# A change to a kernel

A Trainium2 kernel in raw Bass. Each change is traced through the code before it is run; then its result is given, and at the end why.

## The inputs

From the reference program:

~~~python
D_MODEL = 1024
BATCH = 1
SEQ = 512
DEPTH = 2
GRID_W = 64
CTX_LEN = 256
HEAD_DIM = 64
NA_HEADS = 4
NA_ROWS = 8
NA_COLS = 16
MLA_HEADS = 4
MLA_Q_LORA = 256
MLA_KV_LORA = 192
MLA_NOPE = 64
MLA_ROPE = 32
MLA_V = 64
SG_GROUPS = 4
SG_CHUNK = 128
SG_WIDTH = 256
GQA_HEADS = 4
GQA_KV_HEADS = 2
N_BRANCH = 4
BRANCH_WIDTH = 256
FFN_DIM = 2816
CONV_WIDTH = 3
Q_BLOCK = 128
ROPE_THETA = 10000.0
EPS = 1e-6
NEG_INF = -1e30
NA_IN = 3 * NA_HEADS * HEAD_DIM
MLA_IN = MLA_Q_LORA + MLA_KV_LORA + MLA_ROPE
SG_IN = 2 * SG_WIDTH
GQA_IN = (GQA_HEADS + 2 * GQA_KV_HEADS) * HEAD_DIM
IN_WIDTH = NA_IN + MLA_IN + SG_IN + GQA_IN
kernel_name = "hybrid_natten_mla_gmlp_gqa_diffusion_block"
~~~

The reference program's inputs, by name, type and shape:

~~~text
x: float32 [1, 512, 1024]
c: float32 [1, 1024]
ctx: float32 [1, 256, 1024]
c_ctx: float32 [1024]
w_ada: float32 [2, 1024, 6144]
b_ada: float32 [2, 6144]
w_in: float32 [2, 1024, 2272]
na_q_norm: float32 [2, 64]
na_k_norm: float32 [2, 64]
na_rpb: float32 [2, 4, 15, 31]
mla_cq_norm: float32 [2, 256]
mla_ckv_norm: float32 [2, 192]
mla_w_uq: float32 [2, 256, 384]
mla_w_ukv: float32 [2, 192, 512]
mla_q_norm: float32 [2, 96]
mla_k_norm: float32 [2, 96]
sg_v_norm: float32 [2, 256]
sg_w_s: float32 [2, 4, 128, 128]
sg_b_s: float32 [2, 4, 128]
gqa_q_norm: float32 [2, 64]
gqa_k_norm: float32 [2, 64]
w_branch: float32 [2, 4, 256, 1024]
w_gate: float32 [2, 4, 1024, 1024]
b_gate: float32 [2, 4, 1024]
w_out: float32 [2, 1024, 1024]
w_up: float32 [2, 1024, 5632]
conv_w: float32 [2, 3, 5632]
conv_b: float32 [2, 5632]
w_down: float32 [2, 2816, 1024]
~~~

## The kernel

This version passes the check below. Parts that the changes do not touch are left out, as marked.

~~~python
from contextlib import ExitStack
import concourse.bass as bass
from concourse import mybir
F32 = mybir.dt.float32
F32R = mybir.dt.float32r
ALU = mybir.AluOpType
ACT = mybir.ActivationFunctionType
AX = mybir.AxisListType
P = 128
D = 1024
KT = D // P
SEQ, CTX = 512, 256
T = SEQ + CTX
# ... lines 14 to 16 left out
NHEAD = 4
# ... lines 18 to 23 left out
NAW = 896
# ... lines 25 to 50 left out
scores s_cross s_tab s_top s_max s_exp s_rinv s_tr s_pt s_pu s_pv s_out s_mul s_hi s_lo
# ... lines 52 to 64 left out
def mod_tiles(l):
    return (ADA_T, 2) if l < DEPTH - 1 else (ADA_T - ADA_1, 1)
def segs(w):
    return [(0, SEQ), (SEQ, CTX)] if w == T else [(0, SEQ)]
def halves(w):
    return [(SEQ, CTX), (0, SEQ)] if w == T else [(0, SEQ // 2), (SEQ // 2, SEQ // 2)]
def stream(s0):
    return 1 if s0 >= SEQ else 0
class Unit:
    def __init__(self, kind, pair, heads, q0, keys, table):
        self.kind, self.pair, self.heads, self.q0, self.keys, self.table = kind, pair, heads, q0, keys, table
        self.n = sum(n for _, n in keys)
        self.groups = [(a, min(a + 4, 2 * self.n // P)) for a in range(0, 2 * self.n // P, 4)]
        self.stores = 2 if kind == "gs" else 1
    def column(self, c):
        for k0, n in self.keys:
            if c < n:
                return k0 + c, n - c
            c -= n
def units(l):
    out = []
    for kind in ("mla", "gs", "na"):
        for p, heads in enumerate(((0, 3), (1, 2)) if kind == "gs" else ((0, 1), (2, 3))):
            for j in range(SEQ // P):
                if kind == "na":
                    k0, n, tc = NA_WIN[j]
                    out.append(Unit(kind, p, heads, j * P, [(SEQ, CTX), (k0, n)], tc))
                else:
                    out.append(Unit(kind, p, heads, j * P, [(0, T)], None))
            if width(l) == T:
                for j in range(CTX // P):
                    out.append(Unit(kind, p, heads, SEQ + j * P, [(SEQ, CTX)], None))
    return out
def units_until(kind, l):
    return max(u for u, x in enumerate(units(l)) if x.kind == kind) + 1
def stores_before(us, u):
# ... lines 101 to 106 stand in the diff
    return sum(on_dve(x, g) == dve for x in us[:u] for g in range(len(x.groups)))
def bank_turns(us):
    turns = []
    for u, x in enumerate(us):
        turns += [("tr", u, g) for g in range(len(x.groups))]
        if u:
            turns.append(("out", u - 1, 0))
    return turns + [("out", len(us) - 1, 0)]
class Tile:
    def __init__(self, name, visit, w, last=True, rows=P):
        self.name, self.visit, self.w, self.last, self.rows = name, visit, w, last, rows
def in_tiles(l):
    w = width(l)
    return [Tile("ckv0", 0, T), Tile("ckv1", 1, T, rows=96), Tile("gk", 2, T), Tile("cq0", 3, w), Tile("cq1", 4, w),
            Tile("gq0", 5, w), Tile("gq1", 6, w), Tile("uk0", 7, T, last=False), Tile("uk1", 7, T), Tile("nk0", 8, T),
            Tile("nk1", 9, T), Tile("uq0", 12, w, last=False), Tile("uq1", 12, w), Tile("nq0", 13, w),
            Tile("nq1", 14, w), Tile("uq2", 15, w, last=False), Tile("uq3", 15, w)]
def turn(t):
    return t if t <= 10 else t + 2
NV_TURNS = (11, 12)
class Item:
    def __init__(self, to, src, rows, w, gain, idx=0, rope=None, z=None):
        self.to, self.src, self.rows, self.w, self.gain, self.idx, self.rope = to, src, rows, w, gain, idx, rope
        self.z = len(src) if z is None else z
def items(l):
    w = width(l)
    at = {x.name: t for t, x in enumerate(in_tiles(l))}
    def mk(h):
        return Item("mk", [(at["uk%d" % h], 0, P, M_64)], (0, P), T, C_MK2, 2 * h, z=2)
    def mq(h):
        return Item("mq", [(at["uq%d" % h], 0, P, M_MLA)], (0, P), w, C_MQ, h, rope=2)
    def gq(t):
        return Item("gq", [(at["gq%d" % t], 0, P, M_64)], (0, P), w, C_GQ, t, rope=0)
    def nq(t):
        return Item("nq", [(at["nq%d" % t], 0, P, M_64)], (0, P), w, C_NAQ, t, z=len(segs(w)))
    def nk(t):
        return Item("nk", [(at["nk%d" % t], 0, P, M_64)], (0, P), T, C_NAK, t, z=2)
    return [Item("ckv", [(at["ckv0"], 0, P, M_192), (at["ckv1"], 0, HD, M_192)], (0, P), T, C_CKV),
            Item("kr", [(at["ckv1"], 64, 96, M_MLA)], (64, 96), T, C_MK, rope=2),
            Item("gk", [(at["gk"], 0, P, M_64)], (0, P), T, C_GK, 0, rope=0),
            Item("cq", [(at["cq0"], 0, P, M_256), (at["cq1"], 0, P, M_256)], (0, P), w, C_CQ),
            gq(0), gq(1), mk(0), mk(1), nk(0), nk(1), mq(0), mq(1), nq(0), nq(1), mq(2), mq(3)]
def events():
    g, s = (lambda t: ("gemm", t)), (lambda i: ("stat", i))
    return [g(0), g(1), s(0), g(2), s(1), g(3), s(2), g(4), s(3), g(5), s(4), g(6), g(7), g(8), s(5), s(6), g(9),
            s(7), g(10), s(8), s(9), ("values", 0), g(11), g(12), s(10), s(11), g(13), s(12), g(14), g(15), g(16),
            s(13), s(14), ("gates", 0), s(15)]
def z_after(its, i):
    return sum(x.z for x in its[:i + 1])
def last_item(its, t):
    return max(i for i, x in enumerate(its) if any(src[0] == t for src in x.src))
def in_counts(l):
    its = items(l)
    n_rope = sum(i.rope is not None for i in its)
    return dict(sq=sum(len(i.src) for i in its), ss=len(its), y0=len(its), y_sq=len(its), newton=2 * len(its),
                in_raw=len(in_tiles(l)), in_zn=sum(i.z for i in its), in_hi=4, in_lo=4, rope_shuf=n_rope,
                rope_step=3 * n_rope, kr_copy=3, sub_gemm=3, nv_copy=4, nv_tr=2, nv_store=2, tok_copy=3, sg_u=2, sg_act=1,
                sg_sq=width(l) // P, sg_y0=1, sg_step=4, sg_vn=width(l) // P, sg_mix=2, sg_add=2, sg_o=2, sg_hi=2,
                sg_lo=2)
# ... lines 166 to 172 stand in the diff
    return dict(sq=KT + 2, sq_sum=KT - 1, out_half=2, ss=2, y0=2, y_sq=2, newton=4, norm_u=2 * KT, norm_hi=2 * KT,
                norm_lo=2 * KT)
def first_norm_counts():
    return dict(sq=KT, y0=1, y_sq=1, newton=2, norm_u=2 * KT, norm_hi=2 * KT, norm_lo=2 * KT)
FIRST_LOADS = (("scale", 0), ("scale", 1), ("x", 0), ("scale", 2), ("x", 1), ("scale", 3), ("x", 2), ("scale", 4),
               ("x", 3), ("scale", 5), ("scale", 6), ("scale", 7), ("shift", 0), ("w", 0), ("shift", 1), ("w", 1),
               ("shift", 2), ("shift", 3), ("shift", 4), ("shift", 5), ("shift", 6), ("shift", 7))
SHIFT_BATCHES = ((0, 2), (2, 4), (4, 8))
def shift_batch(j):
    return next(b for b, (j0, j1) in enumerate(SHIFT_BATCHES) if j < j1)
E7_BEHIND = {T: 4, SEQ: 2}
SPLIT_BEHIND = {T: 1, SEQ: 0}
MERGE_COUNTS = dict(sub_gemm=3 * KT, br_copy=NBR * KT, gate_sig=NBR * KT, gate_mul=NBR * KT,
                    gate_add=(NBR - 1) * KT, y_hi=KT, y_lo=KT)
def up_counts(w, n):
    return dict(up_lin=2 * n, up_tap=(2 * len(segs(w)) - 1) * 2 * n, up_conv=2 * n, up_act=n, up_mul=n, up_hi=n,
                up_lo=n)
def hybrid_backbone_kernel(nc, x_in, cc_in, cb_in, w_ada, w_mod, w_all, par, sg_gain, sg_ws, sg_bs, bias_na, mask_na,
                           adab_in, mats_in, rope_in, out):
    x_spill = nc.dram_tensor("x_spill", (P, KT * T), F32, kind="Internal").ap()
    es = ExitStack()
    with es:
        def sb(name, shape, dt=F32):
            return es.enter_context(nc.sbuf_tensor(name, shape, dt))
        def sem(name):
            return es.enter_context(nc.semaphore(name))
        XY = sb("XY", [P, KT * T])
        H_hi, H_lo = sb("H_hi", [P, KT, T], F32R), sb("H_lo", [P, KT, T], F32R)
        f_at = -(-nc.sbuf_base // 32) * 32
        F_hi, F_lo = sb("F_hi", [P, KT, T], F32R), sb("F_lo", [P, KT, T], F32R)
        FA = nc.alloc_sbuf_tensor_at("FA", [P, 2 * KT, T], F32, offset=f_at)
        W_st = sb("W_st", [P, 2, BW])
        W_hi, W_lo = sb("W_hi", [P, 2, BW], F32R), sb("W_lo", [P, 2, BW], F32R)
        RA = sb("RA", [P, 7680])
        TM = sb("TM", [P, 5, T])
        PAR, MOD = sb("PAR", [P, N_PAR]), sb("MOD", [P, 2, ADA_T + ADA_1])
# ... lines 209 to 212 left out
        SM = sb("SM", [P, 64])
        PS = es.enter_context(nc.psum_tensor("PS", [P, 4096], F32))
        X3 = XY[:, :].rearrange("p (k t) -> p k t", k=KT)
        TAB = XY[:, 0:NHEAD * NAW].rearrange("p (h n) -> p h n", h=NHEAD)
# ... lines 217 to 264 left out
        EPSB = SM[:, 63:64]
        def f_store(f, ft, r0, r1, q0, kind):
            if kind == "na" and q0 < SEQ:
                return f[r0:r1, ft, 0:SEQ].rearrange("p (r c) -> p c r", c=GRID_W)[:, q0 // 8:q0 // 8 + 16, :]
            return f[r0:r1, ft, q0:q0 + P]
        def score_set(u, n):
            at = set_at(u)
            return PS[:, at:at + 2 * T].rearrange("p (h t) -> p h t", h=2)[:, :, 0:n]
        def set_at(u):
            return 1536 * ((u + 1) % 2)
        def f_pairs(f, unit, o):
            kind = unit.kind
            if kind == "gs":
                spots = [(HD * (h % 2), HD * (h % 2) + HD, 6 + h // 2) for h in unit.heads]
            else:
                spots = [(0, P, (2 if kind == "mla" else 0) + unit.pair)]
            return [(f_store(f, ft, r0, r1, unit.q0, kind), o_part(o, r0, r1, unit.q0, kind)) for r0, r1, ft in spots]
        def o_part(o, r0, r1, q0, kind):
            o = o[r0:r1, :]
            return o.rearrange("p (c r) -> p c r", r=8) if kind == "na" and q0 < SEQ else o
        def operands(kind, h):
            if kind == "mla":
                return MQ[h][0:MLA_K, :], MK[h][0:MLA_K, :], MV, HD * h
            r = HD * (h % 2)
            if kind == "na":
# ... lines 290 to 303 left out
        S = {n: sem(n) for n in SIGNALS}
# ... lines 305 to 330 left out
        def _(sp):
# ... lines 332 to 349 left out
            for l in range(DEPTH):
                b0 = B_LAYER * l
                for v, stored in enumerate(IN_BLOCKS):
                    if b0 + v >= 2:
                        load(b0 + v, (b0 + v) % 2, B_LAYER_STORED * l + stored)
                for v, stored in enumerate(MERGE_HEAD):
# ... lines 356 to 368 left out
        def _(pool):
            done_rope = [0]
            def rotate(l):
                tt = nc.gpsimd.tensor_tensor
                for it in items(l):
                    if it.rope is None:
                        continue
# ... lines 376 to 383 left out
                    tt(dl, dl, s, ALU.add).then_inc(S["rope_step"], 1)
# ... lines 385 to 401 left out
            for l in range(DEPTH):
# ... lines 403 to 419 left out
                pool.dma_start(TAB, bias_na[l]).then_inc(S["bias_loaded"], 16)
# ... lines 421 to 423 left out
                for h in range(NHEAD):
                    if l == DEPTH - 1:
                        pool.wait_ge(S["scores"], units_done + units_until("gs", l) - 2 + h)
                    nc.gpsimd.tensor_tensor(TAB[:, h, :], TAB[:, h, :], MASK, ALU.add).then_inc(S["mask_step"], 1)
# ... lines 428 to 441 left out
        def _(pe):
# ... lines 443 to 450 left out
            def gemm(pi, w, slot, terms):
                n = len(terms)
                for s0, sn in segs(w)[::-1] if pi % 2 else segs(w):
                    for k, (c, r, m, hi, lo) in enumerate(terms):
                        for q, (x, y) in enumerate(((W_hi, hi), (W_hi, lo), (W_lo, hi))):
# ... lines 456 to 458 left out
            def gemm_k(pi, w, slot, k, n, hi, lo):
                for s0, sn in segs(w):
                    for q, (x, y) in enumerate(((W_hi, hi), (W_hi, lo), (W_lo, hi))):
# ... lines 462 to 464 left out
            def two_early_tiles(w, b, p):
                n_hi, n_lo = base["norm_hi"] - 2 * KT, base["norm_lo"] - 2 * KT
                for h, (s0, sn) in enumerate(halves(w)):
                    lag = KT if h == 0 else 3
                    for step in range(KT + lag):
                        for t, k in ((0, step), (1, step - lag)):
                            if not 0 <= k < KT:
                                continue
# ... lines 473 to 477 left out
                            for q, (x, y) in enumerate(((W_hi, H_hi), (W_hi, H_lo), (W_lo, H_hi))):
# ... lines 479 to 486 left out
            def f_terms(cols, first, rows=(P, P), m=P):
                return [(c, rows[k % 2], m, F_hi[:, first + k, :], F_lo[:, first + k, :]) for k, c in enumerate(cols)]
# ... lines 489 to 512 left out
            def first_norm():
# ... lines 514 to 528 left out
                for step in range(KT + 2):
                    for t, k in ((1, step - 2), (0, step)):
                        if not 0 <= k < KT:
                            continue
# ... lines 533 to 546 left out
            def statistic(its, i):
                it = its[i]
                c = sum(len(x.src) for x in its[:i])
# ... lines 550 to 552 left out
                for s0, sn in segs(it.w):
                    for q, (_, r0, r1, mat) in enumerate(it.src):
# ... lines 555 to 557 left out
            def in_stage(l, ph):
# ... lines 559 to 567 left out
                def part(pi, w, slot, terms, k0, k1):
                    for k in range(k0, k1):
                        c, r, m, hi, lo = terms[k]
                        for s0, sn in segs(w):
                            for q, (x, y) in enumerate(((W_hi, hi), (W_hi, lo), (W_lo, hi))):
# ... lines 573 to 584 left out
                def value_tiles(due):
                    for p in NV_TURNS:
                        free_pair(p)
                    for g in range(2):
                        b = b0 + V_NV + g
                        have_block(b)
                        for m in range(2):
                            for kk in range(4):
                                k = 4 * g + kk
                                c = 256 * kk + P * m
                                for s0, sn in segs(T):
                                    for q, (x, y) in enumerate(((W_hi, H_hi), (W_hi, H_lo), (W_lo, H_hi))):
# ... lines 597 to 601 left out
                def with_statistics(p, x, terms, due):
                    k = 0
                    for n, i in enumerate(due):
# ... lines 605 to 611 left out
                for what, t in events()[2:]:
                    if what == "stat":
                        due.append(t)
                        continue
# ... lines 616 to 633 left out
                def nv_transposes(at, tbs):
                    for n, (tb, m) in enumerate((tb, m) for tb in tbs for m in range(2)):
# ... lines 636 to 668 left out
                for tb in range(6):
                    o = PS[:, 1536 + 256 * tb:1536 + 256 * tb + 256]
                    for k, r in enumerate((P, HD)):
# ... lines 672 to 690 left out
            def attention(l):
                us, turns = units(l), bank_turns(units(l))
                def chunk(u, i, c, n):
                    q, k, *_ = operands(us[u].kind, us[u].heads[i])
# ... lines 695 to 697 left out
                def scores(u):
                    wait(pe, "s_exp", base["s_exp"] + 2 * (u - 1) if u >= 2 else 0)
                    n = us[u].n
                    if us[u].kind == "mla":
# ... lines 702 to 714 left out
                    ins.then_inc(S["scores"], 1)
                def my_bank(*turn):
                    t = turns.index(turn)
                    if t >= 2:
# ... lines 719 to 721 left out
                        else:
                            dve = on_dve(us[u], g)
                            n = copies_before(us, u, dve) + sum(on_dve(us[u], x) == dve for x in range(g + 1))
                            pe.wait_ge(S["s_pu" if dve else "s_pt"], base["s_pu" if dve else "s_pt"] + n)
                    return bank(6 + t % 2)
                def transposes(u, g):
                    first, stop = us[u].groups[g]
                    nk = us[u].n // P
                    pe.wait_ge(S["s_exp"], base["s_exp"] + 2 * u + (2 if stop > nk else 1))
# ... lines 731 to 735 left out
                    ins.then_inc(S["s_tr"], 1)
                def values(u):
                    b = my_bank("out", u, 0)
                    wait(pe, "s_pt", base["s_pt"] + copies_before(us, u + 1, False))
                    wait(pe, "s_pu", base["s_pu"] + copies_before(us, u + 1, True))
                    pe.wait_ge(S["s_rinv"], base["s_rinv"] + u + 1)
                    nk = us[u].n // P
                    for t in range(nk):
                        kt = us[u].column(P * t)[0] // P
                        for i, h in enumerate(us[u].heads):
                            _, _, v, c = operands(us[u].kind, h)
# ... lines 747 to 749 left out
                    for i, h in enumerate(us[u].heads):
                        o0, e = HD * (h % 2), 44 + 2 * (u % 2) + i
                        ins = mm(b[o0:o0 + HD, P:2 * P], SM[:, e:e + 1].to_broadcast([P, HD]), MT[:, M_ID, :],
# ... lines 753 to 755 left out
                pe.wait_ge(S["rope_step"], base["rope_step"] + 3 * sum(x.rope is not None for x in items(l)))
                pe.wait_ge(S["kr_copy"], base["kr_copy"] + 3)
                pe.wait_ge(S["tok_copy"], base["tok_copy"] + 3)
                scores(0)
                pe.wait_ge(S["sg_add"], base["sg_add"] + 1)
                scores(1)
                pe.wait_ge(S["sg_add"], base["sg_add"] + 2)
                for u in range(len(us)):
                    for g in range(len(us[u].groups)):
                        if g == min(2, len(us[u].groups) - 1) and u + 2 < len(us):
                            scores(u + 2)
# ... lines 767 to 772 left out
            def merge(l, ph):
# ... lines 774 to 784 left out
                def body(i, _):
                    for u in range(2):
                        b = b0 + (NBR + 1) * u
                        if first(i) and u == 0:
# ... lines 789 to 794 left out
                            continue
# ... lines 796 to 801 left out
            def out_tiles(w, k_tiles, free, made, pair_read, tail=False):
# ... lines 803 to 815 left out
                def body(i, _):
                    for u in range(2):
                        if first(i):
                            continue
# ... lines 820 to 828 left out
                for h, (s0, sn) in enumerate(halves(w)):
                    for t in (KT - 2, KT - 1):
# ... lines 831 to 833 left out
                        for k in range(k_tiles):
                            for q, (x, y) in enumerate(((W_hi, F_hi), (W_hi, F_lo), (W_lo, F_hi))):
# ... lines 836 to 843 left out
            def ffn(l):
                w = width(l)
                for g, n in enumerate(GROUPS):
# ... lines 847 to 849 left out
                    def body(i, _):
                        for u in range(4):
                            if first(i) and g == 0 and u < 2:
                                continue
# ... lines 854 to 881 left out
        def _(act):
# ... lines 883 to 912 left out
            def load_root_table():
                op(SM[:, 57:58], EPSB, ACT.Abs_reciprocal_sqrt)
            def first_norm():
# ... lines 916 to 929 left out
                for k in range(KT):
                    for h, (s0, sn) in enumerate(halves(T)):
# ... lines 932 to 939 left out
            def in_stage(l, ph):
# ... lines 941 to 944 left out
                def square(t):
                    nonlocal squares
                    for i, (tile, r0, r1, _) in ((i, src) for i, it in enumerate(its) for src in it.src):
                        if tile != t:
                            continue
                        if squares >= 2:
                            users = [m for m, it in enumerate(its) for _ in it.src]
# ... lines 952 to 956 left out
                def compressed_hi(i):
                    nonlocal n_hi
                    for q, (tile, s0, s1, _) in enumerate(its[i].src):
# ... lines 960 to 963 left out
                later = behind_root = None
                for what, t in events():
                    if what == "values":
# ... lines 967 to 974 left out
                        continue
                    if what == "gates":
# ... lines 977 to 980 left out
                        continue
                    if what == "gemm":
# ... lines 983 to 1007 left out
                        if later is not None:
                            compressed_hi(later)
                            later = None
# ... lines 1011 to 1014 left out
                        continue
# ... lines 1016 to 1026 left out
                    if it.to == "cq" and l:
                        later = t
                    elif it.to in ("cq", "ckv"):
                        compressed_hi(t)
                    if behind_root is not None:
                        square(behind_root)
                        used(0, 0, b0 + tiles[behind_root].visit)
                        behind_root = None
                def store_nv(n, tbs):
                    act.wait_ge(S["nv_tr"], base["nv_tr"] + n + 1)
                    op(NV[:, tbs[0]:tbs[1], :].rearrange("p a b -> p (a b)"),
                       PS[:, 3072:3072 + 256 * (tbs[1] - tbs[0])], ACT.Copy).then_inc(S["nv_store"], 1)
                used(0, 0, b0 + V_TOK)
                store_nv(0, (0, 4))
                used(0, 0, b0 + V_TOK + 1)
                used(0, 0, b0 + V_TOK + 2)
                store_nv(1, (4, 6))
                act.wait_ge(S["block_done"], b0 + V_TOK + 4)
                op(GV[:, :, :], BANKS[:, :, 0:P], ACT.Copy).then_inc(S["tok_copy"], 1)
                act.wait_ge(S["in_zn"], base["in_zn"] + z_after(its, 99))
                op(SV[:, 0:w // P, :], BANKS[:, 0:w // P, P:P + 256], ACT.Gelu_apprx_tanh).then_inc(S["tok_copy"], 1)
                op(SU[:, 0, 0:w], SU[:, 0, 0:w], ACT.Gelu_apprx_tanh).then_inc(S["sg_act"], 1)
                used(0, 0, b0 + V_TOK + 3)
                n_ch = w // P
                act.wait_ge(S["tok_copy"], base["tok_copy"] + 2)
                for n in range(n_ch):
                    op(TM[:, n // 3, 256 * (n % 3):256 * (n % 3) + 256], SV[:, n, :], ACT.Square,
                       accum_out=SM[:, n:n + 1]).then_inc(S["sg_sq"], 1)
                act.wait_ge(S["sg_sq"], base["sg_sq"] + n_ch)
                op(SM[:, 8:8 + n_ch], SM[:, 0:n_ch], ACT.Abs_reciprocal_sqrt, scale=1.0 / 256, bias=EPSB
                   ).then_inc(S["sg_y0"], 1)
                act.wait_ge(S["block_done"], b0 + V_SU1 + 1)
                op(SU[:, 1, 0:w], pair(3, w), ACT.Gelu_apprx_tanh).then_inc(S["sg_u"], 1)
                act.wait_ge(S["block_done"], b0 + V_MV + 1)
                op(MV[:, :, :].rearrange("p a b -> p (a b)"), PS[:, 1536:3072], ACT.Copy).then_inc(S["tok_copy"], 1)
                done[0] = b0 + B_IN
            def attention(l):
# ... lines 1064 to 1070 stand in the diff
                       accum_out=SM[:, 40 + e:41 + e]).then_inc(S["s_exp"], 1)
                def store_hi(u):
                    act.wait_ge(S["s_mul"], base["s_mul"] + u + 1)
                    for o, x in f_pairs(F_hi, us[u], OUT[:, 0:P]):
                        op(o, x, ACT.Copy).then_inc(S["s_hi"], 1)
                def copy_pt(u, g):
                    first, stop = us[u].groups[g]
                    act.wait_ge(S["s_tr"], base["s_tr"] + groups_before(us, u) + g + 1)
                    wait(act, "s_pv", base["s_pv"] + u - 1 if u >= 2 else 0)
                    op(PT[u % 2][:, P * first:P * stop], bank(6 + turns.index(("tr", u, g)) % 2)[:, 0:P * (stop - first)],
                       ACT.Copy).then_inc(S["s_pt"], 1)
# ... lines 1082 to 1087 stand in the diff
                        store_hi(u - 2)
                    if u + 1 < len(us):
                        exp(u + 1, 0)
                    if u >= 2 and later:
                        store_hi(u - 2)
                    if len(us[u].groups) > 1 and not on_dve(us[u], 1):
                        copy_pt(u, 1)
                    if u + 1 < len(us):
                        exp(u + 1, 1)
                    for g in range(2, len(us[u].groups)):
                        copy_pt(u, g)
                    if u == 0:
                        for g in range(2):
                            act.wait_ge(S["sg_o"], base["sg_o"] + g + 1)
                            op(F_hi[:, 4 + g, 0:w], SU[:, g, 0:w], ACT.Copy).then_inc(S["sg_hi"], 1)
                        used(0, 0, done[0] - 2)
                        used(0, 0, done[0] - 1)
                store_hi(len(us) - 2)
                store_hi(len(us) - 1)
                base.advance(**in_counts(l))
                base.advance(**att_counts(l))
            def merge(l, ph):
                begin(act, ph, "pe", "dve")
                w, b0 = width(l), done[0]
                def silu_c(c):
                    act.wait_ge(cb_loaded[c], 16 * (1 + l * (c == 0)))
                    op(CB[c], CB[c], ACT.Silu).then_inc(S["cb_silu"], 1)
                silu_c(0)
                def split_y(k):
                    act.wait_ge(S["gate_add"], base["gate_add"] + 3 * (k + 1))
                    op(F_hi[:, k, 0:w], X3[:, k, 0:w], ACT.Copy).then_inc(S["y_hi"], 1)
                def copies(i, u, b):
                    for r in range(NBR):
                        if r < NBR - 1:
                            act.wait_ge(S["sub_gemm"], i * 6 + (base["sub_gemm"] + 3 * u + r + 1))
                        else:
# ... lines 1124 to 1136 left out
                def body(i, last):
                    for u in range(2):
                        b = b0 + (NBR + 1) * u
                        if first(i) and u == 0:
# ... lines 1141 to 1147 left out
                            continue
# ... lines 1149 to 1161 left out
            def out_tiles(w, name, last_phase=False, tail=None, reloads=0):
                b0 = done[0]
                def body(i, final):
                    for u in range(2):
                        early = tail is not None
                        if early:
                            used(i, 2, b0 + u)
                        if tail is not None:
# ... lines 1170 to 1174 left out
                if tail is None:
# ... lines 1176 to 1205 left out
            def ffn(l, ph):
                w = width(l)
                for g, n in enumerate(GROUPS):
                    begin(act, ph + 2 * g, "pe", "dve")
                    b0, t0 = done[0], sum(GROUPS[:g])
# ... lines 1211 to 1257 left out
        def _(dve):
# ... lines 1259 to 1273 left out
            def newton(r0, r1, w, n, ss, y, t):
# ... lines 1275 to 1278 left out
                stt(t, m, EPS, t, ALU.add, ALU.mult).then_inc(S["newton"], 1)
                dve.wait_ge(S["newton"], b + 1)
                stt(t, t, -3.0, y, ALU.add, ALU.mult).then_inc(S["newton"], 1)
                dve.wait_ge(S["newton"], b + 2)
            n_mod = [0]
            def one_plus_scale(c):
                m = MOD[:, :, c:c + KT]
                nc.vector.tensor_scalar(m, m, 1.0, -0.5, ALU.add, ALU.mult).then_inc(S["mod_step"], 1)
# ... lines 1287 to 1296 left out
            def scale_sums(j):
                dve.wait_ge(scale_loaded[j], 16)
                for c in range(2):
# ... lines 1300 to 1302 left out
                    nc.vector.tensor_tensor_reduce(SCALE_P, SCALE_W[j], CB[c], 1.0, 0.0, ALU.mult, ALU.add,
                                                   MOD[:, c, SC1 + j:SC1 + j + 1]).then_inc(S["scale_acc"], 1)
            def scales(j0, j1):
                dve.wait_ge(S["adab_loaded"], 16)
                dve.wait_ge(S["scale_acc"], 2 * j1)
                for c in range(2):
                    m = MOD[:, c, SC1 + j0:SC1 + j1]
                    tt(m, m, ADAB[:, SC1 + j0:SC1 + j1], ALU.add).then_inc(S["mod_step"], 1)
# ... lines 1311 to 1313 left out
                nc.vector.tensor_scalar(m, m, 1.0, -0.5, ALU.add, ALU.mult).then_inc(S["mod_step"], 1)
                n_mod[0] += 1
                dve.wait_ge(S["mod_step"], n_mod[0])
            def shifts(b):
# ... lines 1318 to 1320 left out
                for c in range(2):
                    m = MOD[:, c, SH1 + j0:SH1 + j1]
                    tt(m, v[:, c, :], ADAB[:, SH1 + j0:SH1 + j1], ALU.add).then_inc(S["sh_add"], 1)
                dve.wait_ge(S["sh_add"], 2 * b + 2)
            def root(w, h):
# ... lines 1326 to 1330 left out
                stt(t, m, EPS, t, ALU.add, ALU.mult).then_inc(S["newton"], 1)
                dve.wait_ge(S["newton"], b + 1)
                stt(t, t, -3.0, y, ALU.add, ALU.mult).then_inc(S["newton"], 1)
# ... lines 1334 to 1340 left out
            def low(w, h, k, sh):
                s0, sn = halves(w)[h]
                dve.wait_ge(S["norm_hi"], base["norm_hi"] + KT * h + k + 1)
                stt(H_lo[:, k, s0:s0 + sn], NU[k % 3][:, s0:s0 + sn], MOD[:, stream(s0), sh + k:sh + k + 1],
                    H_hi[:, k, s0:s0 + sn].bitcast(F32), ALU.add, ALU.subtract).then_inc(S["norm_lo"], 1)
            def first_norm():
# ... lines 1347 to 1349 left out
                nc.vector.tensor_reduce(SH_SUM, MT[:, M_ID, :].rearrange("p (g m) -> p m g", g=4)[:, 0:2, :], AX.X,
                                        ALU.add).then_inc(S["sh_sum"], 1)
# ... lines 1352 to 1356 left out
                stt(NRT, m, EPS, NRT, ALU.add, ALU.mult).then_inc(S["newton"], 1)
                dve.wait_ge(S["newton"], 1)
                stt(NRT, NRT, -3.0, NY0, ALU.add, ALU.mult).then_inc(S["newton"], 1)
# ... lines 1360 to 1368 left out
                def low(k):
                    for h, (s0, sn) in enumerate(halves(T)):
                        dve.wait_ge(S["norm_hi"], 2 * k + h + 1)
                        stt(H_lo[:, k, s0:s0 + sn], NU[k % 3][:, s0:s0 + sn],
                            MOD[:, stream(s0), SH1 + k:SH1 + k + 1], H_hi[:, k, s0:s0 + sn].bitcast(F32),
                            ALU.add, ALU.subtract).then_inc(S["norm_lo"], 1)
# ... lines 1375 to 1392 left out
            def in_stage(l, ph):
# ... lines 1394 to 1403 left out
                order, later = events(), None
                if l:
                    nq1 = order.index(("gemm", next(t for t, x in enumerate(tiles) if x.name == "nq1")))
# ... lines 1407 to 1409 left out
                for what, t in order:
                    if what == "values":
                        used(0, 0, b0 + V_NV)
                        used(0, 0, b0 + V_NV + 1)
                        continue
                    if what == "gates":
                        used(0, 0, b0 + V_SU0)
                        continue
                    if what == "gemm":
                        if tiles[t].last:
                            used(0, 0, b0 + tiles[t].visit)
                        if later is not None:
                            compressed_lo(later)
                            later = None
                        continue
# ... lines 1425 to 1427 left out
                    for q, (tile, s0, s1, _) in enumerate(it.src):
# ... lines 1429 to 1451 left out
                    if it.to == "cq" and l:
                        later = t
                    elif it.to in ("cq", "ckv"):
                        compressed_lo(t)
                    if it.rope is not None:
                        dve.wait_ge(S["in_zn"], base["in_zn"] + z)
                        dl, s = rope_operands(it)
                        wait(dve, "rope_step", base["rope_step"] + 3 * n_rope)
                        nc.vector.stream_shuffle(s, dl, ROT_MLA if it.rope else ROT_GQA).then_inc(S["rope_shuf"], 1)
                        n_rope += 1
                for v in range(V_TOK, V_TOK + 4):
                    used(0, 0, b0 + v)
                n_ch = w // P
                c = [base["sg_step"]]
                ms, y, t = SM[:, 0:n_ch], SM[:, 8:8 + n_ch], SM[:, 16:16 + n_ch]
                def step(ins):
                    ins.then_inc(S["sg_step"], 1)
                    c[0] += 1
                    dve.wait_ge(S["sg_step"], c[0])
                dve.wait_ge(S["sg_loaded"], 48 * (l + 1))
                dve.wait_ge(S["sg_y0"], base["sg_y0"] + 1)
                step(nc.vector.tensor_scalar(ms, ms, 1.0 / 256, EPS, ALU.mult, ALU.add))
                step(tt(t, ms, y, ALU.mult))
                step(stt(t, t, -0.5, y, ALU.mult, ALU.mult))
                step(stt(t, t, 1.5, y, ALU.add, ALU.mult))
                for n in range(n_ch):
                    stt(SV[:, n, :], SV[:, n, :], SM[:, 16 + n:17 + n], SGG, ALU.mult, ALU.mult
                        ).then_inc(S["sg_vn"], 1)
                for g in range(2):
                    dve.wait_ge(S["sg_mix"], base["sg_mix"] + g + 1)
                    o, u = SGO[:, 0:w], SU[:, g, 0:w]
                    if g == 0:
                        dve.wait_ge(S["sg_act"], base["sg_act"] + 1)
                    else:
                        dve.wait_ge(S["sg_u"], base["sg_u"] + 2)
                    wait(dve, "sg_o", base["sg_o"] + g)
                    tt(o.rearrange("p (n q) -> p n q", q=P), pair(3 * g, w).rearrange("p (n q) -> p n q", q=P),
                       SGB[:, g:g + 1, :].to_broadcast([P, n_ch, P]), ALU.add).then_inc(S["sg_add"], 1)
                    dve.wait_ge(S["sg_add"], base["sg_add"] + g + 1)
                    tt(u, o, u, ALU.mult).then_inc(S["sg_o"], 1)
# ... lines 1492 to 1513 stand in the diff
                    first, stop = us[u].groups[g]
                    dve.wait_ge(S["s_tr"], base["s_tr"] + groups_before(us, u) + g + 1)
                    wait(dve, "s_pv", base["s_pv"] + u - 1 if u >= 2 else 0)
                    nc.vector.tensor_copy(PT[u % 2][:, P * first:P * stop],
                                          bank(6 + turns.index(("tr", u, g)) % 2)[:, 0:P * (stop - first)]
                                          ).then_inc(S["s_pu"], 1)
                def inverse(u):
                    e = 2 * (u % 2)
                    dve.wait_ge(S["s_exp"], base["s_exp"] + 2 * u + 2)
                    wait(dve, "s_pv", base["s_pv"] + u - 1 if u >= 2 else 0)
                    nc.vector.reciprocal(SM[:, 44 + e:46 + e], SM[:, 40 + e:42 + e]).then_inc(S["s_rinv"], 1)
                def scaled(u):
                    b = bank(6 + turns.index(("out", u, 0)) % 2)
                    dve.wait_ge(S["s_pv"], base["s_pv"] + u + 1)
                    wait(dve, "s_lo", base["s_lo"] + stores_before(us, u))
                    nc.vector.tensor_copy(OUT, b[:, 0:2 * P]).then_inc(S["s_out"], 1)
                    dve.wait_ge(S["s_out"], base["s_out"] + u + 1)
                    tt(OUT[:, 0:P], OUT[:, 0:P], OUT_R, ALU.mult).then_inc(S["s_mul"], 1)
                def store_lo(u):
                    dve.wait_ge(S["s_hi"], base["s_hi"] + stores_before(us, u + 1))
                    for (lo, x), (hi, _) in zip(f_pairs(F_lo, us[u], OUT[:, 0:P]),
                                                f_pairs(F_hi, us[u], OUT[:, 0:P])):
                        sub(lo, x, hi).then_inc(S["s_lo"], 1)
                maximum(0)
                maximum(1)
                for u in range(len(us)):
# ... lines 1540 to 1554 stand in the diff
                            sub(F_lo[:, 4 + g, 0:w], SU[:, g, 0:w], F_hi[:, 4 + g, 0:w]).then_inc(S["sg_lo"], 1)
                        used(0, 0, done[0] - 2)
                        used(0, 0, done[0] - 1)
                store_lo(len(us) - 2)
                scaled(len(us) - 1)
                store_lo(len(us) - 1)
                base.advance(**in_counts(l))
                base.advance(**att_counts(l))
            def merge(l, ph):
                begin(dve, ph, "pe", "act")
                w, b0 = width(l), done[0]
                n_mod_tiles, streams = mod_tiles(l)
                per = 2 * n_mod_tiles // KT
                def mod_tile(i, s):
                    dve.wait_ge(mod_loaded[s % 2], i * (8 * per) + (8 * ADA_T * l + 16 * (s // 2 + 1)))
                    for c in range(streams):
                        if first(i) and s == 0:
                            dve.wait_ge(S["cb_silu"], 2 * l + c + 3)
                        wait(dve, "mod_acc", i * (per * streams) + (2 * ADA_T * l + streams * s + c))
                        if s == 0:
                            wait(dve, "mod_fold", i * streams + KT * l)
                        k = per * c + s
                        nc.vector.tensor_tensor_reduce(MOD_P, MOD_W[s % 2], CB[c], 1.0, 0.0, ALU.mult, ALU.add,
                                                       MOD_ACC[:, k:k + 1]).then_inc(S["mod_acc"], 1)
                def fold(i):
                    dve.wait_ge(S["mod_acc"], i * (per * streams) + (2 * ADA_T * l + streams * per))
                    for c in range(streams):
                        tt(MOD[:, c, bass.ds(i * per + ADA_1, per)], MOD_ACC[:, per * c:per * (c + 1)],
                           ADAB[:, bass.ds(i * per + (ADA_T * l + ADA_1), per)], ALU.add).then_inc(S["mod_fold"], 1)
                def split_y(k):
                    dve.wait_ge(S["y_hi"], base["y_hi"] + k + 1)
                    sub(F_lo[:, k, 0:w], X3[:, k, 0:w], F_hi[:, k, 0:w]).then_inc(S["y_lo"], 1)
                def body(i, last):
                    for u in range(2):
                        b = b0 + (NBR + 1) * u
                        y = XY[:, bass.ds(i * (2 * T) + u * T, w)]
# ... lines 1591 to 1595 left out
                        for r in range(NBR):
# ... lines 1597 to 1603 left out
                            if r:
# ... lines 1605 to 1607 left out
                                tt(y, y, t, ALU.add).then_inc(S["gate_add"], 1)
# ... lines 1609 to 1624 left out
            def out_tiles(w, gate, name, last_phase=False, tail=None, reloads=0):
                b0 = done[0]
                def body(i, final):
                    for u in range(2):
                        early = tail is not None
# ... lines 1630 to 1636 left out
                        for c, (s0, sn) in enumerate(segs(w)):
                            x = XY[:, bass.ds(i * (2 * T) + (u * T + s0), sn)]
                            ins = stt(x, pair(u)[:, s0:s0 + sn], MOD[:, c, bass.ds(i * 2 + (gate + u), 1)], x,
                                      ALU.mult, ALU.add)
                        ins.then_inc(S[name], 1)
                        if tail is not None and u == 0 and not first(i):
                            dve.wait_ge(S["sq"], i * 2 + (base["sq"] + 1))
                            dve.wait_ge(S["sq_sum"], i * 2 + (base["sq_sum"] - 1))
                            tt(TT[:, 0:w], TT[:, 0:w], SQ[0][:, 0:w], ALU.add).then_inc(S["sq_sum"], 1)
                        if tail is not None and u == 1:
                            dve.wait_ge(S["sq"], i * 2 + (base["sq"] + 2))
                            if first(i):
                                tt(TT[:, 0:w], SQ[0][:, 0:w], SQ[1][:, 0:w], ALU.add).then_inc(S["sq_sum"], 1)
                            else:
                                dve.wait_ge(S["sq_sum"], i * 2 + base["sq_sum"])
                                tt(TT[:, 0:w], TT[:, 0:w], SQ[1][:, 0:w], ALU.add).then_inc(S["sq_sum"], 1)
                        if not early:
                            used(i, 2, b0 + u, stop=final and last_phase)
                if tail is None:
# ... lines 1656 to 1661 left out
                def residual(t, h):
# ... lines 1663 to 1668 left out
                    stt(x, pair(t % 2)[:, s0:s0 + sn], MOD[:, stream(s0), gate + t:gate + t + 1], x, ALU.mult, ALU.add
                        ).then_inc(S[name], 1)
                def seventh_square(h):
# ... lines 1672 to 1674 left out
                    tt(TT[:, s0:s0 + sn], TT[:, s0:s0 + sn], SQ[0][:, s0:s0 + sn], ALU.add).then_inc(S["sq_sum"], 1)
# ... lines 1676 to 1702 left out
            def ffn(l, ph):
                w = width(l)
                taps = 2 * len(segs(w)) - 1
                for g, n in enumerate(GROUPS):
                    begin(dve, ph + 2 * g, "pe", "act")
                    b0, t0 = done[0], sum(GROUPS[:g])
                    def body(i, _):
                        for u in range(4):
# ... lines 1711 to 1716 left out
                            for s0, sn in segs(w):
                                e = s0 + sn
                                for cw, oo, ii in ((C_W0, (s0 + 1, e), (s0, e - 1)), (C_W2, (s0, e - 1), (s0 + 1, e))):
                                    ins = stt(o[:, oo[0]:oo[1]], ps[:, ii[0]:ii[1]],
                                              PAR[:, bass.ds(i * 2 + (cw + col), 1)], o[:, oo[0]:oo[1]],
                                              ALU.mult, ALU.add)
# ... lines 1723 to 1764 left out
def kernel(**inputs):
# ... lines 1766 to 1796 left out
    for l in range(DEPTH):
# ... lines 1798 to 1836 left out
        for i, c in enumerate((C_W0, C_W1, C_W2)):
# ... lines 1838 to 1853 left out
    for e, (first, dim, rows) in enumerate(((0, HD, P), (64, 32, 96))):
# ... lines 1855 to 1862 left out
    arrays = dict(x_in=x_in, cc_in=cc_in, cb_in=cb_in, w_ada=w_ada, w_mod=w_mod, w_all=np.stack(blocks), par=np.stack(pars),
# ... lines 1864 to 1867 left out
    for name in arrays:
        arrays[name] = np.ascontiguousarray(arrays[name], dtype=f)
        args[name] = nc.dram_tensor(name, arrays[name].shape, F32, kind="ExternalInput").ap()
    out = nc.dram_tensor("out", (P, KT, SEQ), F32, kind="ExternalOutput").ap()
# ... lines 1872 to 1874 left out
~~~

## The check

Each version is built for the chip and then run in the instruction-level simulator with its race detector on. The run must end, and the outputs must be finite and agree with the reference within bounds. A version can fail by a data race, a semaphore race, a deadlock, NaN or inf, wrong values, a read of memory that it has not written, or a refusal by the build. The simulator fills memory that was never written with NaN and refuses most reads of bytes that still belong to an earlier tile.

## Change 1, to the kernel above

~~~diff
--- before.py
+++ after.py
@@ -101,6 +101,10 @@
     return sum(x.stores for x in us[:u])
 def groups_before(us, u):
     return sum(len(x.groups) for x in us[:u])
+def by_head(x):
+    return x.table is None and x.n == T
+def maxima_before(us, u):
+    return sum(2 if by_head(x) else 1 for x in us[:u])
 def on_dve(x, g):
     return x.kind != "na" and g == 1
 def copies_before(us, u, dve):
@@ -166,7 +170,7 @@
 def att_counts(l):
     us = units(l)
     n, g, tables = len(us), groups_before(us, len(us)), sum(x.table is not None for x in us)
-    return dict(scores=n, s_max=n, s_exp=2 * n, s_rinv=n, s_tr=g, s_pt=copies_before(us, n, False),
+    return dict(scores=n, s_max=maxima_before(us, n), s_exp=2 * n, s_rinv=n, s_tr=g, s_pt=copies_before(us, n, False),
                 s_pu=copies_before(us, n, True), s_pv=n, s_out=n, s_mul=n, s_hi=stores_before(us, n),
                 s_lo=stores_before(us, n), s_tab=2 * tables, s_top=tables)
 def norm_counts():
@@ -1064,7 +1068,7 @@
                 us, turns, w = units(l), bank_turns(units(l)), width(l)
                 def exp(u, i):
                     n, e = us[u].n, 2 * (u % 2) + i
-                    act.wait_ge(S["s_max"], base["s_max"] + u + 1)
+                    act.wait_ge(S["s_max"], base["s_max"] + maxima_before(us, u + 1))
                     if u >= 2:
                         act.wait_ge(S["s_tr"], base["s_tr"] + groups_before(us, u - 1))
                     op(PB[u % 2][i][:, 0:n], score_set(u, n)[:, i, :], ACT.Exp, bias=SM[:, 32 + e:33 + e],
@@ -1082,6 +1086,12 @@
                 exp(0, 0)
                 exp(0, 1)
                 for u in range(len(us)):
+                    if len(us[u].groups) == 1 and u + 1 < len(us):
+                        exp(u + 1, 0)
+                        exp(u + 1, 1)
+                        store_hi(u - 2)
+                        copy_pt(u, 0)
+                        continue
                     copy_pt(u, 0)
                     later = us[u].kind != "na"
                     if u >= 2 and not later:
@@ -1492,22 +1502,37 @@
                 done[0] = b0 + B_IN
             def attention(l):
                 us, turns, w, n_tab = units(l), bank_turns(units(l)), width(l), [0]
-                def maximum(u):
+                def maximum_of(u, i):
+                    e = 32 + 2 * (u % 2) + i
+                    nc.vector.tensor_reduce(SM[:, e:e + 1], score_set(u, T)[:, i, :], AX.X, ALU.max, negate=True
+                                            ).then_inc(S["s_max"], 1)
+                def with_table(u, i):
+                    x = us[u]
+                    m, h = x.keys[1][1], x.heads[i]
+                    s = score_set(u, x.n)[:, i, CTX:CTX + m]
+                    nc.vector.tensor_tensor_reduce(s, TAB[:, h, x.table:x.table + m], s, 1.0, SM[:, 48 + i:49 + i],
+                                                   ALU.add, ALU.max, SM[:, 50 + i:51 + i]).then_inc(S["s_tab"], 1)
+                def maximum(u, between=None):
                     x, e = us[u], 2 * (u % 2)
                     dve.wait_ge(S["scores"], base["scores"] + u + 1)
+                    if by_head(x):
+                        maximum_of(u, 0)
+                        if between is not None:
+                            scaled(between)
+                        maximum_of(u, 1)
+                        return
                     if x.table is None:
                         nc.vector.tensor_reduce(SM[:, 32 + e:34 + e], score_set(u, x.n), AX.X, ALU.max, negate=True
                                                 ).then_inc(S["s_max"], 1)
                         return
                     dve.wait_ge(S["mask_step"], NHEAD * l + max(x.heads) + 1)
-                    m = x.keys[1][1]
                     nc.vector.tensor_reduce(SM[:, 48:50], score_set(u, CTX), AX.X, ALU.max).then_inc(S["s_top"], 1)
                     n_tab[0] += 1
                     dve.wait_ge(S["s_top"], base["s_top"] + n_tab[0])
-                    for i, h in enumerate(x.heads):
-                        s = score_set(u, x.n)[:, i, CTX:CTX + m]
-                        nc.vector.tensor_tensor_reduce(s, TAB[:, h, x.table:x.table + m], s, 1.0, SM[:, 48 + i:49 + i],
-                                                       ALU.add, ALU.max, SM[:, 50 + i:51 + i]).then_inc(S["s_tab"], 1)
+                    with_table(u, 0)
+                    if between is not None:
+                        scaled(between)
+                    with_table(u, 1)
                     dve.wait_ge(S["s_tab"], base["s_tab"] + 2 * n_tab[0])
                     nc.vector.tensor_scalar_mul(SM[:, 32 + e:34 + e], SM[:, 50:52], -1.0).then_inc(S["s_max"], 1)
                 def copy_pt(u, g):
@@ -1540,15 +1565,21 @@
                     inverse(u)
                     if len(us[u].groups) > 1 and on_dve(us[u], 1):
                         copy_pt(u, 1)
-                    later = us[u].kind != "na"
-                    if u >= 2 and not later:
-                        store_lo(u - 2)
-                    if u + 2 < len(us):
-                        maximum(u + 2)
-                    if u >= 2 and later:
-                        store_lo(u - 2)
-                    if u:
-                        scaled(u - 1)
+                    parted = u + 2 < len(us) and (by_head(us[u + 2]) or us[u + 2].table is not None)
+                    if u and parted:
+                        if u >= 2:
+                            store_lo(u - 2)
+                        maximum(u + 2, between=u - 1)
+                    else:
+                        later = us[u].kind != "na"
+                        if u >= 2 and not later:
+                            store_lo(u - 2)
+                        if u + 2 < len(us):
+                            maximum(u + 2)
+                        if u >= 2 and later:
+                            store_lo(u - 2)
+                        if u:
+                            scaled(u - 1)
                     if u == 0:
                         for g in range(2):
                             dve.wait_ge(S["sg_hi"], base["sg_hi"] + g + 1)
~~~

### Trace

1. Hunks in order.
- H1: adds `by_head` (no table, `n == T`) and `maxima_before` (2 per by-head unit, else 1).
- H2: the `s_max` total in `att_counts` becomes `maxima_before(us, n)`.
- H3: ScalarE `exp` waits on `s_max >= maxima_before(us, u + 1)`.
- H4: ScalarE branch for one-group units: `exp(u+1, 0)`, `exp(u+1, 1)`, `store_hi(u-2)`, `copy_pt(u, 0)`; touches `s_mul`, `s_tr`, `s_pt`, `s_hi`, PB, banks 6/7.
- H5: VectorE `maximum` split per head, with `scaled(between)` in the middle; `SM[:, 32:36]`, `SM[:, 48:52]`, OUT, `s_tab`.
- H6: VectorE loop; for `parted`, `store_lo(u-2)` then `maximum(u+2, between=u-1)`.

2. Units, layer 0, taking `width(0) == T`: per kind and pair, 4 latent units then 2 context units, 36 in all. Latent mla/gs: n=768, 12 tiles, 3 groups. Context: n=256, one group `(0,4)`. One-group units: u = 4,5,10,11,...,34,35. `NA_WIN` is left out; a latent na unit has n > 256, so at least 2 groups. With w = SEQ no one-group unit exists. So `store_hi(u-2)` always has u >= 4. u=35 fails `u + 1 < len(us)` and takes the old path. The `continue` never skips the `u == 0` block.

3. `s_max` counts. Units 0..3 give 2 each (8), units 4,5 one each (10), unit 6 reaches 12. `exp(0, i)` waits 2, `exp(4)` 9, `exp(5)` 10, `exp(6)` 12. All increments come from VectorE in unit order, and each wait lands on the end of a unit. H2 matches. The other `base.advance` calls use the same `att_counts`.

4. `maximum_of`: `score_set(u, T)[:, i, :]` is [128,768] from PSUM, output `SM[:, e:e+1]`, e = 32+2(u%2)+i, the columns `exp` reads as bias. Is the bias of unit u overwritten by `maximum(u+2)` early? `inverse(u)` precedes it with `s_exp >= 2u+2`, both exps of unit u. Closed. `with_table` has the old operands, since `x.heads[i]` equals the old `h`.

5. PSUM banks. Set at 0: head 0 columns 0..767, head 1 768..1535, sharing bank 1. `exp` waits for both maxima, so ScalarE does not start on this set while VectorE is reading it. The other set is 1536..3071, banks 3..5. `scaled` reads bank 6 or 7 after `s_pv >= u+1`. No new bank sharing.

6. VectorE order in `parted`: `store_lo(u-2)` comes before `scaled(u-1)`, whose wait `s_lo >= stores_before(us, u-1)` is met by it. `parted` implies `by_head` or table, so `between` is always executed; `scaled` runs once per unit, in order. For u=0, `maximum(2)` is called without `between`.

7. New dependency: `s_max` for unit u+2 now completes after `scaled(u-1)`, needing `values(u-1)` on TensorE. By `bank_turns`, out(u-1) follows the transposes of u. The TensorE loop tail is left out (767-772); `bank_turns` gives the intended order. `values(u-1)` waits on `s_pt`/`s_pu` through unit u-1 and `s_rinv >= u`, and `my_bank` waits on the turn two back.

8. Cycle test, three-group u. ScalarE iteration u: `exp(u+1)` needs `maximum(u+1)` in VectorE iteration u-1, which needs `store_lo(u-3)`, hence `store_hi(u-3)` (ScalarE iteration u-1), and `values(u-2)`. That needs copies through u-2, and its bank's turn two back is tr(u-1, 1), copied by VectorE in iteration u-1 before the maximum (mla/gs), or by ScalarE iteration u-1 (na). All earlier. It also needs `scores(u+1)`, issued in TensorE iteration u-1, waiting `s_exp >= 2u`, the exps of u-1, done in ScalarE iteration u-2. For two-group u-1, the turn two back is tr(u-1,0), ScalarE iteration u-1. No cycle.

9. One-group units, turns: tr(3,0..2), out2, tr(4,0), out3, tr(5,0), out4, tr(6,0), tr(6,1), tr(6,2), out5.
ScalarE iteration 4: `exp(5)` needs `s_max >= 10`, `maximum(5)` in VectorE iteration 3 (not parted, us[5] is context). Order there: `inverse(3)`, copy(3,1), `maximum(5)`. `scores(5)` is issued in TensorE iteration 3 at g=2 and needs exps of 3. tr(3,1) precedes it. `exp(5)` also waits `s_tr >= groups_before(4)`, transposes of 3; tr(3,2) waits on the copy of tr(3,0), ScalarE iteration 3. Met. `store_hi(2)` needs `scaled(2)`, VectorE iteration 3, after `store_lo(1)` (ScalarE iteration 3) and `values(2)` (turn two back tr(3,1)). `copy_pt(4,0)` needs tr(4,0). TensorE iteration 4 first issues `scores(6)`, waiting `s_exp >= 10`, exps of 4, done in ScalarE iteration 3. tr(4,0) waits for the copy of tr(3,2). `s_pv >= 3` is `values(2)`. Met.

10. ScalarE iteration 5: `exp(6)` needs `s_max >= 12`, VectorE iteration 4, parted: `inverse(4)`, `store_lo(2)` (ScalarE iteration 4), `maximum_of(6,0)`, `scaled(3)`. `values(3)` needs copies through unit 3, and its bank's turn two back is out2, freed by `scaled(2)`; it follows tr(4,0). It does not need `copy_pt(5,0)`. `s_tr >= groups_before(5)` is tr(4,0). Met. `store_hi(3)` follows `scaled(3)`. `copy_pt(5,0)`: TensorE iteration 5 `scores(7)` waits `s_exp >= 12`, exps of 5, done; tr(5,0) waits the copy of tr(4,0), ScalarE iteration 4. Met.

11. Iteration 6: ScalarE `copy_pt(6,0)`; TensorE must pass out4 (after out3's release by `scaled(3)`, copies through 4), `tr(6,0)` waits copy(5,0). `exp(7,0)` needs VectorE iteration 5: `inverse(5)`, `store_lo(3)`, `scaled(4)` needing `values(4)`. Met. tr(6,1) waits on out4 released by `scaled(4)`. No cycle.

12. Into na: u=22,23 context gs, us[24] has a table. VectorE iteration 22 waits `mask_step`, from GpSimd waiting `scores >= units_until("gs")-2+h` only in the last layer: with 16 units before na, up to 17 for h=3. `maximum(16)` needs heads 0,1: scores >= 15, met; `scores(16)` is issued in TensorE iteration 14. End: iteration 34 `exp(35)` needs `maximum(35)`, VectorE iteration 33, na order `store_lo(31)` first, from ScalarE iteration 33. Met. Iteration 35 old path: `copy_pt(35,0)`, `store_hi(33)`.

13. Data hazards in H4. PB[(u+1)%2] rewrite is guarded by `s_tr >= groups_before(us, u)`. Accumulator `SM[:, 40+e]` of unit u+1 overwrites that of u-1, read by `inverse(u-1)`; `exp(u+1)` waits on `maximum(u+1)`, issued after `inverse(u-1)` on the FIFO VectorE queue. The unprinted line 1071 region holds no further wait to check. OUT: `scaled(u-1)` waits `s_lo` after `store_lo(u-2)`, which waited `s_hi`, so ScalarE's read of OUT is complete. `s_hi` and `s_pt` stay in unit order.

14. Table path: `SM[:, 48:50]` is waited by `s_top`; `s_tab >= 2*n_tab` covers both `with_table` before the negation. The next unit's `SM[:, 50:52]` writes follow an `s_top` wait issued after that negation. `scaled` touches neither.

15. Weighing. Counts agree, no cycle appeared at start, context boundaries or end, and no new operand kind is used. The riskiest point is `exp(6)` ahead of `copy_pt(5,0)` depending on `scaled(3)`; it closes because `values(3)` waits only `copies_before(us, u + 1, ...)` for u=3. The forecast is a pass.

Verdict before the run: it passes the check (chance of passing: 85 in 100).

### Result

The version passed the check.

## Why change 1 passed

A near version failed with a data race:

~~~text
PsumBankConflict: PSUM bank conflict (core 0): Activation READ(PS) and the earlier DVE READ(PS) both use PSUM bank 4, partitions 0-31, and nothing orders them: the earlier instruction is DVE instruction #191 and engine Activation is only synchronized with DVE instructions through #190.
Prior Instruction I-14690 : DVE TensorReduce out=[dt.float32@SM_set+33:[[64, 128], [1, 1]]] in=[dt.float32@PS_set+2304:[[4096, 128], [1, 768]]] op=AluOpType.max axis=AxisListType.X negate=True  update:S[s_max]++1
[cut]
~~~

From that version to this one:

~~~diff
--- before.py
+++ after.py
@@ -1069,5 +1069,5 @@
                 def exp(u, i):
                     n, e = us[u].n, 2 * (u % 2) + i
-                    act.wait_ge(S["s_max"], base["s_max"] + maxima_before(us, u) + (i + 1 if by_head(us[u]) else 1))
+                    act.wait_ge(S["s_max"], base["s_max"] + maxima_before(us, u + 1))
                     if u >= 2:
                         act.wait_ge(S["s_tr"], base["s_tr"] + groups_before(us, u - 1))
~~~

The change splits the maximum of a 768-key unit without a table into two VectorE reads of PSUM, each with its own `s_max` increment. A score set holds two heads of 768 fp32 columns, and a bank holds 512, so the heads share the middle bank. For even u, `set_at(u)` is 1536: head 0 covers 1536..2303, head 1 covers 2304..3071, and both touch bank 4 (2048..2559).

The Trainium skill, "PSUM — Partial Sum Buffer", states that two engines on one bank and quadrant collide even when both only read, and even at disjoint columns. The message agrees.

The line that holds is `act.wait_ge(S["s_max"], base["s_max"] + maxima_before(us, u + 1))`: either `exp` of a unit waits for both maxima. Before the change, one reduce over both heads with one increment gave the same protection.

The near version waited for `maxima_before(us, u) + (i + 1 ...)`, so `exp(u, 0)` needed only head 0's maximum. I-14690 reads `PS_set+2304` and writes `SM_set+33`, which is `maximum_of(u, 1)` for even u. ScalarE was synchronized through #190, likely `maximum_of(u, 0)` with no `scaled` between. The Activation instruction is cut from the message; it is likely `exp(0, 0)`. No chip run is shown.

The trace in hindsight. Step 5 decided it: the heads share a bank and `exp` waits for both maxima, with the counts from step 3 (2, 9, 10, 12 recount). Step 15 ranked a wait cycle as riskiest instead.

Step 13 is false in "The unprinted line 1071 region": `exp` is printed whole, with two waits, on `s_max` and `s_tr`.

Steps 7 to 11 took TensorE's order from `bank_turns`, the loop tail being left out. Step 2 assumed `width` and `NA_WIN`. Step 3 assumed TensorE's unprinted `base.advance`. The pass settles, for the simulator, that no deadlock and no failure from a wrong count arises there.

To carry over. When one PSUM read with one increment is split per head, compute which banks each part covers. If the parts share a bank, check that the other engine's wait counts every part, not just its own head's.
